# A change to a kernel

A Trainium2 kernel in Tile for eight cores. Each change is traced through the code before it is run; then its result is given, and at the end why.

## The inputs

From the reference program:

~~~python
D_MODEL = 1024
BATCH = 1
SEQ = 256
DEPTH = 2
D_MIX = 2 * D_MODEL
D_SSD = D_MIX // 2
SSD_HEAD_DIM = 64
SSD_HEADS = D_SSD // SSD_HEAD_DIM
SSD_GROUPS = 2
SSD_HEADS_PER_GROUP = SSD_HEADS // SSD_GROUPS
SSD_STATE = 128
SSD_CHUNK = 128
CONV_WIDTH = 4
D_CONV = D_SSD + 2 * SSD_GROUPS * SSD_STATE
D_SGU = D_MIX - D_SSD
SGU_HEAD_DIM = 128
SGU_HEADS = D_SGU // SGU_HEAD_DIM
SGU_CHUNK = 128
D_IN_PROJ = D_SSD + D_CONV + SSD_HEADS + 2 * D_SGU
D_FF = 3584
N_EXPERTS = 8
TOP_K = 2
N_DENSE = (DEPTH + 1) // 2
N_MOE = DEPTH // 2
EPS = 1e-6
kernel_name = 'hymba_style_ssd_gmlp_moe_trunk'
_drawn_inputs = setup_float32
def setup_float32(seed: int = 0) -> dict:
    key = jax.random.key(0)
    ks = jax.random.split(key, 24)
    f32 = jnp.float32
    def nrm(k, shape, scale):
        return jax.random.normal(k, shape, f32) * scale
    def gain(k, shape):
        return 1.0 + 0.02 * jax.random.normal(k, shape, f32)
    dt0 = jnp.exp(jax.random.uniform(ks[5], (DEPTH, SSD_HEADS), f32, np.log(1e-3), np.log(1e-1)))
    dt_bias = dt0 + jnp.log(-jnp.expm1(-dt0))
    a_log = jnp.log(jax.random.uniform(ks[6], (DEPTH, SSD_HEADS), f32, 1.0, 16.0))
    return {
        'x': jax.random.normal(ks[0], (BATCH, SEQ, D_MODEL), f32),
        'norm_mix_g': gain(ks[1], (DEPTH, D_MODEL)),
        'w_in': nrm(ks[2], (DEPTH, D_MODEL, D_IN_PROJ), D_MODEL ** -0.5),
        'conv_w': nrm(ks[3], (DEPTH, CONV_WIDTH, D_CONV), CONV_WIDTH ** -0.5),
        'conv_b': nrm(ks[4], (DEPTH, D_CONV), 0.02),
        'dt_bias': dt_bias,
        'a_log': a_log,
        'd_skip': gain(ks[7], (DEPTH, SSD_HEADS)),
        'ssd_norm_g': gain(ks[8], (DEPTH, D_SSD)),
        'sgu_norm_g': gain(ks[9], (DEPTH, D_SGU)),
        'sgu_norm_b': nrm(ks[10], (DEPTH, D_SGU), 0.02),
        'w_spatial': nrm(ks[11], (DEPTH, SGU_HEADS, SGU_CHUNK, SGU_CHUNK), SGU_CHUNK ** -0.5),
        'b_spatial': gain(ks[12], (DEPTH, SGU_HEADS, SGU_CHUNK)),
        'sgu_out_g': gain(ks[13], (DEPTH, D_SGU)),
        'w_out': nrm(ks[14], (DEPTH, D_MIX, D_MODEL), D_MIX ** -0.5),
        'norm_ffn_g': gain(ks[15], (DEPTH, D_MODEL)),
        'ffn_w_gate': nrm(ks[16], (N_DENSE, D_MODEL, D_FF), D_MODEL ** -0.5),
        'ffn_w_up': nrm(ks[17], (N_DENSE, D_MODEL, D_FF), D_MODEL ** -0.5),
        'ffn_w_down': nrm(ks[18], (N_DENSE, D_FF, D_MODEL), D_FF ** -0.5),
        'moe_w_router': nrm(ks[19], (N_MOE, D_MODEL, N_EXPERTS), D_MODEL ** -0.5),
        'moe_w_gate': nrm(ks[20], (N_MOE, N_EXPERTS, D_MODEL, D_FF), D_MODEL ** -0.5),
        'moe_w_up': nrm(ks[21], (N_MOE, N_EXPERTS, D_MODEL, D_FF), D_MODEL ** -0.5),
        'moe_w_down': nrm(ks[22], (N_MOE, N_EXPERTS, D_FF, D_MODEL), D_FF ** -0.5),
        'final_norm_g': gain(ks[23], (D_MODEL,)),
    }
def setup_float32(seed=0):
    import zlib
    import numpy as np
    out = dict(_drawn_inputs(seed))
    spreads = {}
    factors = {'d_skip': 2.914, 'sgu_norm_g': 4.143, 'sgu_norm_b': 2.927, 'final_norm_g': 2.905}
    for name, (base, spread) in spreads.items():
        noise = np.random.default_rng([zlib.crc32(name.encode()), seed]).standard_normal(out[name].shape)
        drawn = base * np.exp(spread * noise) if base else spread * noise
        out[name] = __import__('jax').numpy.asarray(drawn.astype(out[name].dtype))
    for name, factor in factors.items():
        out[name] = (out[name] * factor).astype(out[name].dtype)
    return out
def setup_inputs():
    return {k: jnp.asarray(v).astype(jnp.bfloat16) for k, v in setup_float32(0).items()}
~~~

## The kernel

This version passes the check below.

~~~python
from concourse import mybir
import concourse.bass as bass
from concourse.masks import make_identity
AX = ("core_a", "core_b", "hbm")
G = [list(range(8))]
bf = mybir.dt.bfloat16
f32 = mybir.dt.float32
i32 = mybir.dt.int32
ALU = mybir.AluOpType
ACT = mybir.ActivationFunctionType
X = mybir.AxisListType.X
EPS = 1e-6
DEPTH_DMA = 4
def input_shard_spec():
    v = (None, AX)
    return {
        "norm_ffn_g": v, "dt_bias": v, "a_log": v, "d_skip": v, "ssd_norm_g": v,
        "sgu_norm_g": v, "sgu_norm_b": v, "sgu_out_g": v,
        "w_spatial": (None, AX, None, None), "b_spatial": (None, AX, None),
        "ffn_w_gate": (None, None, AX), "ffn_w_up": (None, None, AX), "ffn_w_down": (None, AX, None),
        "moe_w_router": (None, AX, None),
        "moe_w_gate": (None, None, None, AX), "moe_w_up": (None, None, None, AX),
        "moe_w_down": (None, None, AX, None),
        "final_norm_g": (AX,),
    }
def kernel(tc, ins, outs):
    nc = tc.nc
    V, S, PE, PL = nc.vector, nc.scalar, nc.tensor, nc.gpsimd
    out = outs[0]
    with (
        tc.sbuf_pool(name="const", bufs=1) as cp,
        tc.sbuf_pool(name="wp", bufs=1) as wp,
        tc.sbuf_pool(name="wk", bufs=1) as wk,
        tc.sbuf_pool(name="sm", bufs=2) as sm,
    ):
        pid = nc.sync.partition_id()
        pida = nc.scalar.partition_id()
        pidv = nc.vector.partition_id()
        SYNC = mybir.DependencyInfo(mybir.DependencyClass.Sync, mybir.DependencyReason.DATA)
        hist = []
        def wload(o, i):
            d = nc.sync.dma_start(out=o, in_=i)
            depth = 8 if len(hist) < 20 else DEPTH_DMA
            if len(hist) >= depth:
                tc.add_manual_dep(d.ins, hist[-depth].ins.name, SYNC, reason="throttle")
            hist.append(d)
            return d
        idb = cp.tile([128, 128], bf, name="idb")
        make_identity(nc, idb[:])
        idf = cp.tile([128, 128], f32, name="idf")
        make_identity(nc, idf[:])
        LT = cp.tile([128, 128], f32, name="LT")
        PL.memset(LT[:], 1.0)
        PL.affine_select(LT[:], LT[:], [[1, 128]], ALU.is_ge, 0.0, base=0, channel_multiplier=-1)
        MN = cp.tile([128, 128], f32, name="MN")
        PL.memset(MN[:], 0.0)
        PL.affine_select(MN[:], MN[:], [[1, 128]], ALU.is_ge, -1e30, base=0, channel_multiplier=-1)
        epsc = cp.tile([128, 1], f32, name="epsc")
        V.memset(epsc[:], EPS)
        dum = cp.tile([128, 1], f32, name="dum")
        ltb = cp.tile([128, 128], bf, name="ltb")
        PL.memset(ltb[:], 1.0)
        PL.affine_select(ltb[:], ltb[:], [[1, 128]], ALU.is_gt, 0.0, base=0, channel_multiplier=-1)
        iota9 = cp.tile([128, 9], f32, name="iota9")
        PL.iota(iota9[:], [[1, 9]], base=0, channel_multiplier=0, allow_small_or_imprecise_dtypes=True)
        iot = cp.tile([128, 512], mybir.dt.float16, name="iot")
        PL.iota(iot[:], [[1, 512]], base=0, channel_multiplier=0, allow_small_or_imprecise_dtypes=True)
        def tabload():
            S.add_instruction(mybir.InstLoadActFuncSet(name=nc.get_next_instruction_name(), ins=[], outs=[], act_func_set_id=6))
        ms = tc.manual_schedule(engines={mybir.EngineType.PE, mybir.EngineType.Activation, mybir.EngineType.DVE})
        ms.__enter__()
        xt = wk.tile([128, 8, 130], f32, name="xt", tag="pay8", bufs=2)[:].rearrange("p a b -> p (a b)")[:, 0:1024].bitcast(bf).rearrange("p (c d) -> p c d", c=2)
        xr = ins["x"][0].rearrange("(c p) d -> p c d", p=128)
        for c in range(2):
            wload(xt[:, c], xr[:, c])
        xs = wk.tile([128, 2, 128], bf, name="xs")
        g0r = cp.tile([16, 128], bf, name="g0r")
        prc = cp.tile([96, 128], bf, name="prc")
        prb = cp.tile([24, 128], bf, name="prb")
        prow = cp.tile([64, 128], bf, name="prow")
        V.memset(prow[:], 0.0)
        S.dma_start(out=g0r[:], in_=ins["norm_mix_g"].rearrange("l (k p) -> (l k) p", p=128))
        S.dma_start(out=prc[:], in_=ins["conv_w"].rearrange("l k (c p) -> (l k c) p", p=128))
        S.dma_start(out=prb[:], in_=ins["conv_b"].rearrange("l (c p) -> (l c) p", p=128))
        tabload()
        ss0 = sm.tile([128, 2], f32, name="ss0")
        junk = wk.tile([128, 1024], bf, name="junk", bufs=1)
        for c in range(2):
            S.activation(junk[:], xt[:, c], ACT.Square, accum_out=ss0[:, c:c + 1])
        bcs = cp.tile([128, 12], bf, name="bcs")
        for i, n in enumerate(("dt_bias", "a_log", "d_skip")):
            PL.dma_start(out=bcs[:, 4 * i:4 * i + 4], in_=ins[n].rearrange("a b -> (a b)").partition_broadcast(128))
        S.dma_start(out=xs[:], in_=xr[:, :, bass.ds(pida * 128, 128)])
        for r, n in ((38, "ssd_norm_g"), (40, "sgu_norm_g"), (42, "sgu_norm_b"), (44, "sgu_out_g"), (46, "norm_ffn_g")):
            PL.dma_start(out=prow[r:r + 2], in_=ins[n][:, :])
        PL.dma_start(out=prow[49:50], in_=ins["final_norm_g"].rearrange("(a b) -> a b", a=1))
        bsB = cp.tile([128, 2, 128], bf, name="bsB")
        PL.dma_start(out=bsB[:], in_=ins["b_spatial"].rearrange("l h i -> (l h i)").partition_broadcast(128).rearrange("p (l i) -> p l i", l=2))
        wsr = cp.tile([128, 2, 128], bf, name="wsr")
        PL.dma_start(out=wsr[:], in_=ins["w_spatial"].rearrange("l h i j -> i (l h) j"))
        wrt = cp.tile([128, 8], bf, name="wrt")
        PL.dma_start(out=wrt[:], in_=ins["moe_w_router"][0])
        win, wout, gu, guf, dn = [], [], [], [], []
        goff = (pid // 4) * 128
        def load_mixer(l):
            w = wp.tile([128, 8, 770], bf, name=f"win{l}", tag="win", bufs=2)
            wi = ins["w_in"][l].rearrange("(k p) f -> p k f", p=128)
            for dst, n, off in ((640, 128, pid * 128 + 3600), (768, 2, pid * 2 + 2560), (512, 128, pid * 128 + 2576), (0, 128, pid * 128 + 1024),
                                (128, 128, goff + 2048), (256, 128, goff + 2304),
                                (384, 128, pid * 128)):
                for kk in ((0, 8),) if n == 2 else ((0, 4), (4, 8)):
                    wload(w[:, kk[0]:kk[1], dst:dst + n], wi[:, kk[0]:kk[1], bass.ds(off, n)])
            win.append(w)
        def load_wout(l):
            w = wp.tile([128, 2, 1024], bf, name=f"wout{l}", tag="wout", bufs=2)
            for i in range(2):
                wload(w[:, i, :], ins["w_out"][l][bass.ds(pid * 128 + 1024 * i, 128), :])
            wout.append(w)
        NG, ND = 4, 3
        gub = [wp.tile([128, 7232], bf, name=f"gub{i}") for i in range(NG)]
        dnb = [wp.tile([128, 4, 1024], bf, name=f"dnb{i}") for i in range(ND)]
        for t in gub:
            V.memset(t[:, 7168:7232], 0.0)
        for t in dnb:
            V.memset(t[64:128, 3], 0.0)
        gsrc = [(ins["ffn_w_gate"][0], ins["ffn_w_up"][0])] + [(ins["moe_w_gate"][0, e], ins["moe_w_up"][0, e]) for e in range(8)]
        dsrc = [ins["ffn_w_down"][0]] + [ins["moe_w_down"][0, e] for e in range(8)]
        def load_gu():
            if len(gu) > 8:
                return
            tf = gub[len(gu) % NG]
            t = tf[:, 0:7168].rearrange("p (k f) -> p k f", k=8)
            for h, src in zip((0, 448), gsrc[len(gu)]):
                r = src.rearrange("(k p) f -> p k f", p=128)
                for kk in range(0, 8, 2):
                    wload(t[:, kk:kk + 2, h:h + 448], r[:, kk:kk + 2, :])
            gu.append(t)
            guf.append(tf)
        def load_dn():
            if len(dn) > 8:
                return
            t, d_ = dnb[len(dn) % ND], dsrc[len(dn)]
            for k in range(3):
                wload(t[:, k], d_[k * 128:k * 128 + 128, :])
            wload(t[0:64, 3], d_[384:448, :])
            dn.append(t)
        load_mixer(0)
        load_wout(0)
        load_gu()
        load_dn()
        load_mixer(1)
        load_wout(1)
        for _ in range(ND - 1):
            load_gu()
            load_dn()
        while len(gu) < NG:
            load_gu()
        oneb = cp.tile([128, 256], bf, name="oneb")
        V.memset(oneb[:], 1.0)
        def newton(v, n, name):
            sh = sm.tile([128, n], i32, name="rsi")
            y = sm.tile([128, n], f32, name="rsy" + name)
            a = sm.tile([128, n], f32, name="rsa")
            def steps():
                V.tensor_scalar(sh[:], v.bitcast(i32), 1, None, op0=ALU.logical_shift_right)
                yield
                V.tensor_scalar(y[:].bitcast(i32), sh[:], -1, 0x5F3759DF, op0=ALU.mult, op1=ALU.add)
                yield
                for _ in range(2):
                    V.tensor_mul(a[:], y[:], y[:])
                    yield
                    V.scalar_tensor_tensor(a[:], a[:], -0.5, v, op0=ALU.mult, op1=ALU.mult)
                    yield
                    V.scalar_tensor_tensor(y[:], a[:], 1.5, y[:], op0=ALU.add, op1=ALU.mult)
                    yield
            return y, steps()
        def rs_act(src, shape, scale, name, pool=None):
            t = (pool or sm).tile(shape, f32, name="rln" + name)
            S.activation(t[:], src, ACT.Ln, scale=scale, bias=epsc[:])
            o = (pool or sm).tile(shape, f32, name="rex" + name)
            S.activation(o[:], t[:], ACT.Exp, scale=-0.5)
            return o
        def table(f):
            if f == ACT.Ln:
                tabload()
            else:
                S.activation(dum[:], epsc[:], f)
        from contextlib import contextmanager
        @contextmanager
        def exchange(*outs):
            with tc.collective(replica_groups=G, shared_outs=[o if isinstance(o, bass.AP) else o[:] for o in outs], sems=len(outs)) as cc:
                left = list(zip(outs, cc.sems))
                def send(src, ag):
                    dst, r = left.pop(0)
                    d_ = dst if isinstance(dst, bass.AP) else dst[:]
                    s_ = src if isinstance(src, bass.AP) else src[:]
                    if ag:
                        cc.remote_dma_broadcast_einops(d_, s_, remote_sem=r, repeat="R p f -> S p R f")
                    else:
                        cc.remote_dma_broadcast_einops(d_, s_, remote_sem=r, rearrange="R p S f -> S p R f")
                    return lambda: cc.wait_inc(r, 16, acquire=[d_])
                yield send
        pp_cm = tc.psum_pool(name="pp", bufs=8)
        pp = pp_cm.__enter__()
        def bank(dt=f32, n=512):
            return pp.tile([128, n], dt, name="ps", tag="ps")
        pb = bank(bf, 1024)
        PE.transpose(pb[:, 0:16], g0r[:], idb[0:16, 0:16])
        g0c = cp.tile([128, 16], f32, name="g0c")
        V.tensor_copy(g0c[:], pb[:, 0:16])
        hT = wk.tile([128, 8, 146], f32, name="hT0", tag="hT", bufs=2)[:].rearrange("p a b -> p (a b)")[:, 0:1024].bitcast(bf).rearrange("p (k t) -> p k t", k=8)
        for c in range(2):
            pxs = [bank(bf, 1024) for _ in range(2)]
            for k in range(8):
                PE.transpose(pxs[k // 4][:, (k % 4) * 128:(k % 4) * 128 + 128], xt[:, c, k * 128:k * 128 + 128], idb[:])
            for h in range(2):
                V.tensor_tensor(hT[:, 4 * h:4 * h + 4, c * 128:c * 128 + 128], pxs[h][:, 0:512].rearrange("p (k t) -> p k t", k=4),
                                g0c[:, 4 * h:4 * h + 4].unsqueeze(2).to_broadcast([128, 4, 128]), op=ALU.mult)
        bcf = cp.tile([128, 12], f32, name="bcf")
        V.tensor_copy(bcf[:], bcs[:])
        pc = cp.tile([128, 64], f32, name="pc")
        pch = cp.tile([128, 64], f32, name="pch")
        dcol = cp.tile([128, 2], f32, name="dcol")
        dg = cp.tile([128, 32, 128], bf, name="dg")
        hres = wk.tile([128, 256], f32, name="hres0", tag="hres", bufs=2)
        wsT = cp.tile([128, 2, 128], bf, name="wsT")
        RR = cp.tile([128, 2, 128], f32, name="R")
        def params0():
            S.activation(bcf[:, 4:8], bcs[:, 4:8], ACT.Exp)
            V.tensor_scalar_mul(bcf[:, 4:8], bcf[:, 4:8], -1.0)
        def params1():
            pb = bank(bf, 1024)
            PE.transpose(pb[:, 0:64], prow[:], idb[0:64, 0:64])
            PE.transpose(pb[:, 64:160], prc[:], idb[0:96, 0:96])
            PE.transpose(pb[:, 160:184], prb[:], idb[0:24, 0:24])
            V.tensor_copy(pc[:], pb[:, 0:64])
            pcv = cp.tile([128, 10, 12], f32, name="pcv")
            V.tensor_copy(pcv[:].rearrange("p a c -> p (a c)"), pb[:, 64:184])
            for i, o in enumerate((pidv, pidv // 4 + 8, pidv // 4 + 10)):
                V.tensor_copy(pc[:, 8 + 8 * i:16 + 8 * i].unsqueeze(2), pcv[:, 0:8, bass.ds(o, 1)])
                V.tensor_copy(pc[:, 32 + 2 * i:34 + 2 * i].unsqueeze(2), pcv[:, 8:10, bass.ds(o, 1)])
            V.tensor_copy(pc[:, 48:49], g0c[:, bass.ds(pidv + 8, 1)])
            dsr = bcf[:, 8:12].rearrange("p (l h) -> p h l", h=2)
            V.tensor_scalar_mul(dcol[0:64], dsr[0:64, 0], 0.5)
            V.tensor_scalar_mul(dcol[64:128], dsr[64:128, 1], 0.5)
            V.tensor_scalar_mul(pch[:], pc[:], 0.5)
        def diags(l, step=lambda: None):
            for i in range(3):
                step()
                for k in range(4):
                    V.tensor_scalar_mul(dg[:, l * 16 + i * 5 + k], idb[:], pc[:, 8 + i * 8 + l * 4 + k:9 + i * 8 + l * 4 + k])
                step()
                V.tensor_scalar_mul(dg[:, l * 16 + i * 5 + 4], idb[:], pc[:, 32 + 2 * i + l:33 + 2 * i + l])
            V.tensor_scalar_mul(dg[:, l * 16 + 15], idb[:], dcol[:, l:l + 1])
        def params2():
            px = bank(bf, 1024)
            for c in range(2):
                PE.transpose(px[:, c * 128:c * 128 + 128], xs[:, c], idb[:])
            S.copy(hres[:], px[:, 0:256])
            pw = bank(bf, 1024)
            for l in range(2):
                PE.transpose(pw[:, l * 128:l * 128 + 128], wsr[:, l], idb[:])
                V.tensor_mul(wsT[:, l], pw[:, l * 128:l * 128 + 128], LT[:])
            pr = bank()
            for l in range(2):
                PE.matmul(pr[:, l * 128:l * 128 + 128], lhsT=oneb[:, 0:128], rhs=wsT[:, l], start=True, stop=True)
                V.scalar_tensor_tensor(RR[:, l], pr[:, l * 128:l * 128 + 128], pc[:, 42 + l:43 + l], bsB[:, l], op0=ALU.mult, op1=ALU.add)
        def gains(l):
            V.tensor_scalar_mul(wout[l][:, 0], wout[l][:, 0], pch[:, 38 + l:39 + l])
            V.tensor_scalar_mul(wout[l][:, 1], wout[l][:, 1], pc[:, 44 + l:45 + l])
        def rows(cols, n, p=None, off=0):
            p = p or bank()
            for j in range(n):
                PE.matmul(p[:, off + j * 128:off + j * 128 + 128], lhsT=cols[:, j:j + 1].to_broadcast([128, 128]), rhs=idf[:], start=True, stop=True)
            return p
        def mixer(l, hT, ssum, hres):
            w = win[l]
            z0 = wk.tile([128, 8, 130], f32, name="z0", tag="z8", bufs=2)
            z1 = wk.tile([128, 8, 130], f32, name="z1", tag="z8", bufs=2)
            vsa = wk.tile([128, 8, 4], f32, name="vsa")
            hTn = wk.tile([128, 1168], f32, name="hTg", tag="hT", bufs=2)[:, 0:1168 if l else 1040].rearrange("p (r f) -> p r f", r=8)
            with exchange(vsa, z0, z1, hTn) as send:
                return mixer_body(l, hT, ssum, hres, w, z0, z1, vsa, hTn, send)
        def mixer_body(l, hT, ssum, hres, w, z0, z1, vsa, hTn, send):
            T = lambda shape, dt, name, bufs=1: wk.tile(shape, dt, name=name, bufs=bufs)
            rs = rs_act(ssum, [128, 2], 1.0 / 1024, "c")
            if l == 0:
                params0()
            pv = bank()
            for c in range(2):
                for k in range(8):
                    PE.matmul(pv[:, c * 256:c * 256 + 130], lhsT=hT[:, k, c * 128:c * 128 + 128], rhs=w[:, k, 640:770], start=k == 0, stop=k == 7)
            if l == 0:
                params1()
            rp = rows(rs, 2)
            rB = T([128, 256], f32, "rB")
            V.tensor_copy(rB[:], rp[:, 0:256])
            if l == 0:
                diags(0)
            def proj(off):
                p = bank()
                for k in range(8):
                    PE.matmul(p[:, 0:256], lhsT=w[:, k, off:off + 128], rhs=hT[:, k, 0:256], start=k == 0, stop=k == 7)
                return p
            dtp = T([128, 4], f32, "dtp")
            for c in range(2):
                V.scalar_tensor_tensor(dtp[:, 2 * c:2 * c + 2], pv[:, c * 256 + 128:c * 256 + 130], rs[:, c:c + 1], bcf[:, 2 * l:2 * l + 2], op0=ALU.mult, op1=ALU.add)
            ab = sm.tile([128, 4], f32, name="ab")
            V.scalar_tensor_tensor(ab[:], dtp[:], -1.0, dtp[:], op0=ALU.mult, op1=ALU.max)
            S.activation(ab[:], ab[:], ACT.Exp, scale=-1.0)
            S.activation(ab[:], ab[:], ACT.Ln, bias=1.0)
            vg = T([128, 2, 128], f32, "vg")
            vst = T([128, 4], f32, "vst")
            for c in range(2):
                S.activation(vg[:, c], pv[:, c * 256:c * 256 + 128], ACT.Gelu, scale=rs[:, c:c + 1], accum_out=vst[:, 2 * c:2 * c + 1])
            pu = proj(512)
            px = proj(0)
            V.scalar_tensor_tensor(dtp[:], dtp[:], 0.0, ab[:], op0=ALU.max, op1=ALU.add)
            da = T([128, 4], f32, "da")
            V.tensor_tensor(da[:].rearrange("p (c h) -> p c h", c=2), dtp[:].rearrange("p (c h) -> p c h", c=2), bcf[:, 4 + 2 * l:6 + 2 * l].unsqueeze(1).to_broadcast([128, 2, 2]), op=ALU.mult)
            us = T([128, 256], f32, "us")
            V.tensor_mul(us[:], pu[:, 0:256], rB[:])
            S.activation(us[:], us[:], ACT.Gelu)
            table(ACT.Tanh if l == 9 else ACT.Exp)
            xp = T([128, 3, 260], bf, "xp")
            V.memset(xp[:, :, 0:3], 0.0)
            for c in range(2):
                jk = sm.tile([128, 128], f32, name="jk", bufs=1)
                V.tensor_tensor_reduce(jk[:], vg[:, c], vg[:, c], 1.0, 0.0, op0=ALU.mult, op1=ALU.add, accum_out=vst[:, 2 * c + 1:2 * c + 2])
            wait_v = send(vst, True)
            V.tensor_mul(xp[:, 0, 3:259], px[:, 0:256], rB[:])
            pcs = bank()
            for j in range(4):
                PE.matmul(pcs[:, j * 128:j * 128 + 128], lhsT=da[:, j:j + 1].to_broadcast([128, 128]), rhs=LT[:], start=True, stop=True)
            pcc = bank()
            PE.matmul(pcc[:, 0:4], lhsT=LT[:], rhs=da[:], start=True, stop=True)
            pB = proj(128)
            pC = proj(256)
            ncs = T([128, 4], f32, "ncs")
            V.tensor_scalar_mul(ncs[:], pcc[:, 0:4], -1.0)
            sg = T([128, 4, 128], f32, "sg")
            for j in range(4):
                V.scalar_tensor_tensor(sg[:, j], pcs[:, j * 128:j * 128 + 128], ncs[:, j:j + 1], MN[:], op0=ALU.add, op1=ALU.add)
            dte = T([128, 2], f32, "dte")
            V.tensor_tensor(dte[:], pcs[:].rearrange("p (j s) -> p j s", j=4)[:, 0:2, 127], ncs[:, 0:2], op=ALU.add)
            V.tensor_mul(xp[:, 1, 3:259], pB[:, 0:256], rB[:])
            DT = T([128, 4, 128], bf, "DT")
            S.activation(DT[:], sg[:], ACT.Exp)
            ecs = T([128, 2, 128], bf, "ecs")
            S.activation(ecs[:], pcs[:, 256:512].rearrange("p (j s) -> p j s", j=2), ACT.Exp)
            S.activation(dte[:], dte[:], ACT.Exp)
            vs = T([128, 4], f32, "vs")
            mu = T([128, 2], f32, "mu")
            va = T([128, 2], f32, "va")
            nm = T([128, 2], f32, "nm")
            rv, nw = newton(va[:], 2, "v")
            def ln_steps():
                wait_v()
                V.tensor_reduce(vs[:], vsa[:].rearrange("p r s -> p s r"), axis=X, op=ALU.add)
                vs2 = vs[:].rearrange("p (c s) -> p s c", s=2)
                yield
                V.tensor_scalar_mul(mu[:], vs2[:, 0], 1.0 / 1024)
                yield
                V.tensor_mul(va[:], mu[:], mu[:])
                yield
                V.scalar_tensor_tensor(va[:], vs2[:, 1], 1.0 / 1024, va[:], op0=ALU.mult, op1=ALU.subtract)
                yield
                V.tensor_scalar(va[:], va[:], 0.0, EPS, op0=ALU.max, op1=ALU.add)
                yield
                yield from nw
                V.scalar_tensor_tensor(nm[:], mu[:], -1.0, rv[:], op0=ALU.mult, op1=ALU.mult)
            ln = ln_steps()
            def step():
                next(ln, None)
            V.tensor_mul(xp[:, 2, 3:259], pC[:, 0:256], rB[:])
            step()
            xc = T([128, 3, 256], bf, "xc")
            def conv(i):
                p = bank()
                for k in range(4):
                    PE.matmul(p[:, 0:256], lhsT=dg[:, l * 16 + i * 5 + k], rhs=xp[:, i, k:k + 256], start=k == 0, stop=False)
                PE.matmul(p[:, 0:256], lhsT=dg[:, l * 16 + i * 5 + 4], rhs=oneb[:, 0:256], start=False, stop=True)
                th = T([128, 256], f32, "th", 2)
                S.activation(th[:], p[:, 0:256], ACT.Tanh, scale=0.5)
                return p, th
            def convout(i, p, th):
                V.scalar_tensor_tensor(xc[:, i], th[:], 1.0, p[:, 0:256], op0=ALU.add, op1=ALU.mult)
            cx = conv(0)
            cB = conv(1)
            if l == 0:
                gains(0)
            convout(0, *cx)
            step()
            pz = proj(384)
            step()
            convout(1, *cB)
            step()
            cC = conv(2)
            dth = T([128, 4], f32, "dth")
            V.tensor_scalar_mul(dth[:], dtp[:], 0.5)
            step()
            dtx = T([128, 2], f32, "dtx")
            V.tensor_mul(dtx[:], dth[:, 0:2], dte[:])
            step()
            zs = T([128, 256], f32, "zs")
            V.tensor_mul(zs[:], pz[:, 0:256], rB[:])
            ptr = bank(bf, 1024)
            for c in range(2):
                PE.transpose(ptr[:, c * 128:c * 128 + 128], xc[:, 0, c * 128:c * 128 + 128], idb[:])
            PE.transpose(ptr[:, 256:384], xc[:, 1, 0:128], idb[:])
            step()
            convout(2, *cC)
            for _ in ln:
                pass
            thz = T([128, 256], f32, "thz")
            S.activation(thz[:], zs[:], ACT.Tanh, scale=0.5)
            pcb = bank()
            for c in range(2):
                PE.matmul(pcb[:, c * 128:c * 128 + 128], lhsT=xc[:, 1, c * 128:c * 128 + 128], rhs=xc[:, 2, c * 128:c * 128 + 128], start=True, stop=True)
            xdt = T([128, 2, 128], bf, "xdt")
            xde = T([128, 128], bf, "xde")
            btk = T([128, 128], bf, "btk")
            for h in range(2):
                S.activation(xde[:, h * 64:h * 64 + 64], ptr[:, h * 64:h * 64 + 64], ACT.Copy, scale=dtx[:, h:h + 1])
            S.activation(btk[:], ptr[:, 256:384], ACT.Copy, scale=0.5)
            for h in range(2):
                for c in range(2):
                    S.activation(xdt[:, c, h * 64:h * 64 + 64], ptr[:, c * 128 + h * 64:c * 128 + h * 64 + 64], ACT.Copy, scale=dth[:, 2 * c + h:2 * c + h + 1])
            ce = T([128, 2, 128], bf, "ce")
            V.scalar_tensor_tensor(ce[:], xc[:, 2, 128:256].unsqueeze(1).to_broadcast([128, 2, 128]), 0.5, ecs[:], op0=ALU.mult, op1=ALU.mult)
            sc = T([128, 4, 128], bf, "sc")
            def scores(c):
                V.scalar_tensor_tensor(sc[:, 2 * c:2 * c + 2], pcb[:, c * 128:c * 128 + 128].unsqueeze(1).to_broadcast([128, 2, 128]), 0.25, DT[:, 2 * c:2 * c + 2], op0=ALU.mult, op1=ALU.mult)
            scores(0)
            scores(1)
            V.scalar_tensor_tensor(zs[:], thz[:], 1.0, zs[:], op0=ALU.add, op1=ALU.mult)
            if l == 0:
                params2()
            pst = bank()
            PE.matmul(pst[:, 0:128], lhsT=btk[:], rhs=xde[:], start=True, stop=True)
            st = T([128, 128], bf, "st")
            V.tensor_copy(st[:], pst[:, 0:128])
            py = bank()
            PE.matmul(py[:, 0:256], lhsT=dg[:, l * 16 + 15], rhs=xc[:, 0], start=True, stop=False, skip_group_check=True)
            for h in range(2):
                o = py[h * 64:h * 64 + 64]
                PE.matmul(o[:, 0:128], lhsT=xdt[:, 0, h * 64:h * 64 + 64], rhs=sc[:, h], start=False, stop=False, skip_group_check=True)
                PE.matmul(o[:, 128:256], lhsT=xdt[:, 1, h * 64:h * 64 + 64], rhs=sc[:, 2 + h], start=False, stop=False, skip_group_check=True)
                PE.matmul(o[:, 128:256], lhsT=st[:, h * 64:h * 64 + 64], rhs=ce[:, h], start=False, stop=True, skip_group_check=True)
            y = T([128, 2, 256], bf, "y")
            sq = T([128, 2, 256], bf, "sq")
            V.tensor_mul(y[:, 0], py[:, 0:256], zs[:])
            vn = T([128, 2, 128], bf, "vn")
            for c in range(2):
                S.activation(vn[:, c], vg[:, c], ACT.Identity, scale=rv[:, c:c + 1], bias=nm[:, c:c + 1])
            pg = bank()
            for c in range(2):
                PE.matmul(pg[:, c * 128:c * 128 + 128], lhsT=vn[:, c], rhs=wsT[:, l], start=True, stop=True)
            S.activation(sq[:, 0], y[:, 0], ACT.Square)
            zz = [z0, z1]
            wz = [None, None]
            def outproj(i, mid=None):
                pay = wk.tile([128, 8, 130], f32, name=f"pay{i}", tag="pay8", bufs=2)
                pw_ = []
                for m2 in range(4):
                    p = bank()
                    for mm in range(2):
                        m = 2 * m2 + mm
                        PE.matmul(p[:, mm * 256:mm * 256 + 256], lhsT=wout[l][:, i, m * 128:m * 128 + 128], rhs=y[:, i], start=True, stop=True)
                    pw_.append(p)
                pss = bank()
                for c in range(2):
                    PE.matmul(pss[:, c:c + 1], lhsT=sq[:, i, c * 128:c * 128 + 128], rhs=oneb[:, 0:1], start=True, stop=True)
                for m2 in range(4):
                    dst = pay[:, 2 * m2:2 * m2 + 2, 0:128].bitcast(bf)
                    src = pw_[m2][:].rearrange("p (a b) -> p a b", a=2)
                    if m2 % 2:
                        S.copy(dst, src)
                    else:
                        V.tensor_copy(dst, src)
                    if m2 == 1 and mid:
                        mid()
                V.tensor_scalar_mul(pay[:, :, 128:130], pss[:, 0:2].unsqueeze(1).to_broadcast([128, 8, 2]), 0.25 if i == 0 else 1.0)
                wz[i] = send(pay, False)
            def sgu_y():
                gt = T([128, 256], f32, "gt")
                V.scalar_tensor_tensor(gt[:].rearrange("p (c i) -> p c i", c=2), pg[:, 0:256].rearrange("p (c i) -> p c i", c=2), pc[:, 40 + l:41 + l], RR[:, l].unsqueeze(1).to_broadcast([128, 2, 128]), op0=ALU.mult, op1=ALU.add)
                V.tensor_mul(y[:, 1], gt[:], us[:])
                S.activation(sq[:, 1], y[:, 1], ACT.Square)
            outproj(0, sgu_y)
            outproj(1)
            table(ACT.Ln)
            hn = wk.tile([128, 256], f32, name="hn", tag="hres", bufs=2)
            for i in range(2):
                z = zz[i]
                wz[i]()
                st_ = sm.tile([128, 2], f32, name="st_")
                V.tensor_reduce(st_[:], z[:, :, 128:130].rearrange("p r s -> p s r"), axis=X, op=ALU.add)
                ry = rs_act(st_[:], [128, 2], 1.0 / 1024, "y")
                p, pr = bank(), bank()
                for r in range(8):
                    PE.matmul(p[:, 0:256], lhsT=idb[:], rhs=z[:, r, 0:128].bitcast(bf), start=r == 0, stop=r == 7)
                    if r == 3:
                        rows(ry, 2, pr)
                rBy = T([128, 256], f32, "rBy")
                S.copy(rBy[:], pr[:, 0:256])
                tt = T([128, 256], f32, "tt")
                V.tensor_mul(tt[:], p[:, 0:256], rBy[:])
                if i == 0:
                    V.tensor_add(hn[:], tt[:], hres[:])
                else:
                    V.tensor_add(hn[:], tt[:], hn[:])
            if l == 0:
                return hn, *share(hn, pc[:, 46:47], hTn, send)
            return hn, *share_tok(hn, hTn, send)
        def share_tok(hn, hTf, send):
            wrg = cp.tile([128, 8], f32, name="wrg")
            V.tensor_scalar_mul(wrg[:], wrt[:], pc[:, 47:48])
            RF = cp.tile([128, 136], f32, name="RF")
            V.memset(RF[:], 0.0)
            V.tensor_copy(RF[:, 0:128], idf[:])
            V.tensor_copy(RF[:, 128:136], wrg[:])
            gffr = bank()
            PE.matmul(gffr[:, 0:128], lhsT=pc[:, 47:48].to_broadcast([128, 128]), rhs=idf[:], start=True, stop=True)
            PE.matmul(gffr[:, 128:256], lhsT=pc[:, 49:50].to_broadcast([128, 128]), rhs=idf[:], start=True, stop=True)
            gB = cp.tile([128, 2, 128], f32, name="gBr")
            V.tensor_copy(gB[:].rearrange("p a b -> p (a b)"), gffr[:, 0:256])
            h3t = wk.tile([128, 2, 128], f32, name="h3t")
            pay = wk.tile([128, 292], bf, name="pay3")
            stt = wk.tile([128, 2, 9], f32, name="stt")
            for c in range(2):
                p = bank()
                PE.matmul(p[:, 0:136], lhsT=hn[:, c * 128:c * 128 + 128], rhs=RF[:], start=True, stop=True)
                V.tensor_mul(pay[:, c * 128:c * 128 + 128], p[:, 0:128], gB[:, 0])
                jk = sm.tile([128, 128], f32, name="jk", bufs=1)
                S.activation(jk[:], p[:, 0:128], ACT.Square, accum_out=stt[:, c, 8:9])
                S.copy(stt[:, c, 0:8], p[:, 128:136])
                S.copy(h3t[:, c], p[:, 0:128])
            V.tensor_copy(pay[:, 256:292].bitcast(f32), stt[:].rearrange("p c s -> p (c s)"))
            send(pay[:].bitcast(f32), True)()
            return hTf, (h3t, gB)
        def share(hn, gcol, hTf, send):
            pay = wk.tile([128, 130], f32, name="pay", bufs=2)
            V.tensor_scalar_mul(pay[:, 0:128].bitcast(bf), hn[:], gcol)
            sq = wk.tile([128, 256], bf, name="hsq")
            S.activation(sq[:], hn[:], ACT.Square)
            ps = bank()
            for c in range(2):
                PE.matmul(ps[:, c:c + 1], lhsT=sq[:, c * 128:c * 128 + 128], rhs=oneb[:, 0:1], start=True, stop=True)
            V.tensor_copy(pay[:, 128:130], ps[:, 0:2])
            send(pay, True)()
            ss = sm.tile([128, 2], f32, name="hss")
            V.tensor_reduce(ss[:], hTf[:, :, 128:130].rearrange("p r s -> p s r"), axis=X, op=ALU.add)
            return hTf.bitcast(bf), ss[:]
        def ffn_up(g, hT, rB, act):
            for m in range(4):
                mw = 64 if m == 3 else 128
                pgu = bank()
                for j in range(2):
                    for k in range(8):
                        PE.matmul(pgu[0:mw, j * 256:j * 256 + 256], lhsT=g[:, k, j * 448 + m * 128:j * 448 + m * 128 + mw], rhs=hT[:, k, 0:256], start=k == 0, stop=k == 7)
                gs = wk.tile([128, 256], f32, name="gs", bufs=2)
                V.tensor_mul(gs[0:mw], pgu[0:mw, 0:256], rB[0:mw])
                sl = wk.tile([128, 256], f32, name="sl", bufs=2)
                S.activation(sl[0:mw], gs[0:mw], ACT.Silu)
                V.tensor_mul(gs[0:mw], pgu[0:mw, 256:512], rB[0:mw])
                V.tensor_mul(act[0:mw, m], gs[0:mw], sl[0:mw])
        hres, hT, ss = mixer(0, hT, ss0[:], hres)
        z = wk.tile([128, 1040], f32, name="z", tag="z8", bufs=2)[:, 0:1024].bitcast(bf).rearrange("p (r t) -> p r t", r=8)
        hTn = wk.tile([128, 1168], f32, name="hTg", tag="hT", bufs=2)[:, 0:1040].rearrange("p (r f) -> p r f", r=8)
        ex = exchange(z, hTn)
        send = ex.__enter__()
        rs = rs_act(ss, [128, 2], 1.0 / 1024, "c")
        table(ACT.Silu)
        rp = rows(rs, 2)
        rB = wk.tile([128, 256], f32, name="rBf")
        V.tensor_copy(rB[:], rp[:, 0:256])
        act = wk.tile([128, 4, 256], bf, name="act", bufs=2)
        ffn_up(gu[0], hT, rB, act)
        table(ACT.Ln)
        diags(1)
        gains(1)
        part = wk.tile([128, 1040], f32, name="part", tag="pay8", bufs=2)[:, 0:1024].bitcast(bf).rearrange("p (r t) -> p r t", r=8)
        for m2 in range(4):
            p = bank()
            for mm in range(2):
                m = 2 * m2 + mm
                for k in range(4):
                    kw = 64 if k == 3 else 128
                    PE.matmul(p[:, mm * 256:mm * 256 + 256], lhsT=dn[0][0:kw, k, m * 128:m * 128 + 128], rhs=act[0:kw, k], start=k == 0, stop=k == 3)
            dst = part[:, 2 * m2:2 * m2 + 2].rearrange("p a b -> p (a b)")
            if m2 % 2:
                S.copy(dst, p[:])
            else:
                V.tensor_copy(dst, p[:])
        load_gu()
        load_dn()
        send(part, False)()
        p = bank()
        for r in range(8):
            PE.matmul(p[:, 0:256], lhsT=idb[:], rhs=z[:, r], start=r == 0, stop=r == 7)
        hn = wk.tile([128, 256], f32, name="hn", tag="hres", bufs=2)
        V.tensor_add(hn[:], p[:, 0:256], hres[:])
        hres = hn
        hT, ss = share(hres, pc[:, 48:49], hTn, send)
        ex.__exit__(None, None, None)
        hres, hTf, (h3t, gB) = mixer(1, hT, ss, hres)
        ms.__exit__(None, None, None)
        hk = hTf.bitcast(bf)
        pp_cm.__exit__(None, None, None)
        pp_cm = tc.psum_pool(name="pm", bufs=1)
        pm = pp_cm.__enter__()
        M8 = [pm.tile([128, 512], f32, name=f"m{i}") for i in range(8)]
        lg = wk.tile([128, 2, 9], f32, name="lg")
        V.tensor_reduce(lg[:].rearrange("p c s -> p (c s)"), hk[:, :, 256:292].bitcast(f32).rearrange("p r s -> p s r"), axis=X, op=ALU.add)
        mx = wk.tile([128, 2, 8], f32, name="mx")
        mi = wk.tile([128, 2, 8], mybir.dt.uint32, name="mi")
        for c in range(2):
            V.max(mx[:, c], lg[:, c, 0:8])
            V.max_index(mi[:, c], mx[:, c], lg[:, c, 0:8])
        mif = wk.tile([128, 2, 2], f32, name="mif")
        V.tensor_copy(mif[:], mi[:, :, 0:2])
        io = iota9[:].unsqueeze(1).unsqueeze(1).to_broadcast([128, 2, 2, 9])
        mb_ = mif[:].unsqueeze(3).to_broadcast([128, 2, 2, 9])
        OH = wk.tile([128, 2, 2, 9], bf, name="OH")
        GT = wk.tile([128, 2, 2, 9], bf, name="GT")
        V.tensor_tensor(OH[:], io, mb_, op=ALU.is_equal)
        V.tensor_tensor(GT[:], io, mb_, op=ALU.is_gt)
        pos = M8[7]
        for c in range(3):
            o = pos[:, c * 9:c * 9 + 9]
            seq = [(oneb[:, 0:128], GT[:, a, b]) for a in range(2) for b in range(2)]
            if c < 2:
                seq += [(ltb[:], OH[:, c, b]) for b in range(2)]
            if c == 1:
                seq += [(oneb[:, 0:128], OH[:, 0, b]) for b in range(2)]
            for q, (a, b) in enumerate(seq):
                PE.matmul(o, lhsT=a, rhs=b, start=q == 0, stop=q == len(seq) - 1)
        offf = wk.tile([128, 9], f32, name="offf")
        V.tensor_copy(offf[:], pos[:, 18:27])
        offi = wk.tile([128, 9], i32, name="offi")
        V.tensor_copy(offi[:], pos[:, 18:27])
        ncf = wk.tile([128, 8], f32, name="ncf")
        V.tensor_sub(ncf[:], offf[:, 1:9], offf[:, 0:8])
        nci = wk.tile([128, 8], i32, name="nci")
        V.tensor_scalar_max(nci[:], ncf[:], 1.0)
        pr_ = wk.tile([128, 2, 2, 9], f32, name="pr_")
        V.tensor_tensor(pr_[:], OH[:], pos[:, 0:18].rearrange("p (c e) -> p c e", c=2).unsqueeze(2).to_broadcast([128, 2, 2, 9]), op=ALU.mult)
        sl4 = wk.tile([128, 2, 2], f32, name="sl4")
        V.tensor_reduce(sl4[:], pr_[:], axis=X, op=ALU.add)
        OB = wk.tile([128, 1024], bf, name="OB", tag="junk", bufs=1)[:].rearrange("p (c s) -> p c s", c=2)
        o2 = wk.tile([128, 2, 512], bf, name="o2")
        for c in range(2):
            V.tensor_scalar(o2[:, c], iot[:], sl4[:, c, 1:2], None, op0=ALU.is_equal)
            V.scalar_tensor_tensor(OB[:, c], iot[:], sl4[:, c, 0:1], o2[:, c], op0=ALU.is_equal, op1=ALU.add)
        rs = rs_act(lg[:, :, 8], [128, 2], 1.0 / 1024, "c")
        htn = wk.tile([128, 8, 146], f32, name="htn", tag="hT", bufs=2)[:].rearrange("p a b -> p (a b)")[:, 0:1024].bitcast(bf).rearrange("p (c k t) -> p c k t", c=2, k=8)
        V.tensor_scalar_mul(htn[:, 0], hk[:, :, 0:128], rs[:, 0:1])
        S.activation(htn[:, 1], hk[:, :, 128:256], ACT.Copy, scale=rs[:, 1:2])
        XT = wp.tile([128, 8, 770], bf, name="XT", tag="win", bufs=2)
        PL.memset(XT[:, :, 512:768], 0.0)
        for k in range(8):
            p = M8[k]
            for c in range(2):
                PE.matmul(p[:], lhsT=htn[:, c, k], rhs=OB[:, c], start=c == 0, stop=c == 1)
            if k % 2:
                S.copy(XT[:, k, 0:512], p[:])
            else:
                V.tensor_copy(XT[:, k, 0:512], p[:])
        dl = wk.tile([128, 2], f32, name="dl")
        V.tensor_sub(dl[:], mx[:, :, 0], mx[:, :, 1])
        V.tensor_mul(dl[:], dl[:], rs[:])
        w2 = wk.tile([128, 2, 2], f32, name="w2")
        for j in range(2):
            S.activation(w2[:, :, j], dl[:], ACT.Sigmoid, scale=1.0 if j == 0 else -1.0)
        GS = wk.tile([128, 4, 256], bf, name="GS")
        for c in range(2):
            V.tensor_scalar(OB[:, c], iot[:], sl4[:, c, 0:1], w2[:, c, 0:1], op0=ALU.is_equal, op1=ALU.mult)
            V.scalar_tensor_tensor(OB[:, c], o2[:, c], w2[:, c, 1:2], OB[:, c], op0=ALU.mult, op1=ALU.add)
        for b in range(4):
            p = M8[4 + b]
            for c in range(2):
                PE.matmul(p[:, c * 128:c * 128 + 128], lhsT=OB[:, c, b * 128:b * 128 + 128], rhs=idb[:], start=True, stop=True)
            V.tensor_copy(GS[:, b], p[:, 0:256])
        nregs, offr = [], []
        for e in range(8):
            nv = nc.values_load(nci[0:1, e:e + 1], engines=[mybir.EngineType.PE], min_val=1, max_val=256)
            sr = PE.shape_register(e)
            PE.move_shape([sr], [[(1, nv)]])
            nregs.append(sr)
            offr.append(nc.values_load(offi[0:1, e:e + 1], engines=[mybir.EngineType.DVE, mybir.EngineType.Activation], min_val=0, max_val=512))
        zo = wp.tile([128, 8, 770], bf, name="zo", tag="win", bufs=2)
        for e in range(8):
            g, d = guf[1 + e], dn[1 + e]
            xe = wp.tile([128, 2, 1024], bf, name="xe", tag="wout", bufs=2)[:].rearrange("p a (b c) -> p (a b) c", b=4)
            V.tensor_copy(xe, XT[:, :, bass.ds(offr[e], 256)])
            act = wk.tile([128, 4, 256], bf, name="act", bufs=2)
            for h in range(2):
                pgt, put = M8[2 * h], M8[2 * h + 1]
                for ps, c0 in ((pgt, 0), (put, 448)):
                    for m in range(2):
                        f = 2 * h + m
                        for k in range(8):
                            PE.matmul(ps[:, m * 256:m * 256 + 256].shape_from_register(nregs[e]), lhsT=g[:, k * 896 + c0 + f * 128:k * 896 + c0 + f * 128 + 128],
                                      rhs=xe[:, k].shape_from_register(nregs[e]), start=k == 0, stop=k == 7)
                sl = wk.tile([128, 512], f32, name="slm", bufs=2)
                S.activation(sl[:], pgt[:], ACT.Silu)
                V.tensor_mul(act[:, 2 * h:2 * h + 2].rearrange("p a b -> p (a b)"), put[:], sl[:])
            for m2 in range(4):
                p = M8[4 + m2]
                for mm in range(2):
                    m = 2 * m2 + mm
                    for k in range(4):
                        PE.matmul(p[:, mm * 256:mm * 256 + 256].shape_from_register(nregs[e]), lhsT=d[:, k, m * 128:m * 128 + 128],
                                  rhs=act[:, k].shape_from_register(nregs[e]), start=k == 0, stop=k == 3)
                dst = zo[:, 2 * m2:2 * m2 + 2, bass.ds(offr[e], 256)]
                src = p[:].rearrange("p (a b) -> p a b", a=2)
                if m2 % 2:
                    S.copy(dst, src)
                else:
                    V.tensor_copy(dst, src)
            load_gu()
            load_dn()
        zr = gub[1][:, 0:4096].rearrange("p (r t) -> p r t", r=8)
        fin = wk.tile([128, 1168], f32, name="fin", tag="hT", bufs=2)[:, 0:1040].rearrange("p (r f) -> p r f", r=8)
        ex = exchange(zr, fin)
        send = ex.__enter__()
        send(zo[:, :, 0:512], False)()
        py = M8[0]
        for b in range(4):
            for r in range(8):
                PE.matmul(py[:, b * 128:b * 128 + 128], lhsT=zr[:, r, b * 128:b * 128 + 128], rhs=idb[:], start=r == 0, stop=r == 7)
        yb = wk.tile([128, 512], bf, name="yb")
        V.tensor_copy(yb[:], py[:])
        pay = wk.tile([128, 2, 130], bf, name="pay4")
        h4 = wk.tile([128, 2, 128], f32, name="h4")
        st4 = wk.tile([128, 2], f32, name="st4")
        for c in range(2):
            p = M8[1 + c]
            for b in range(4):
                PE.matmul(p[:, 0:128], lhsT=GS[:, b, c * 128:c * 128 + 128], rhs=yb[:, b * 128:b * 128 + 128], start=b == 0, stop=b == 3)
            V.tensor_add(h4[:, c], p[:, 0:128], h3t[:, c])
            jk = sm.tile([128, 128], f32, name="jk", bufs=1)
            S.activation(jk[:], h4[:, c], ACT.Square, accum_out=st4[:, c:c + 1])
            V.tensor_mul(pay[:, c, 0:128], h4[:, c], gB[:, 1])
        V.tensor_copy(pay[:, :, 128:130].bitcast(f32), st4[:].unsqueeze(2))
        send(pay[:].bitcast(f32).rearrange("p c f -> p (c f)"), True)()
        ex.__exit__(None, None, None)
        f4 = fin.bitcast(bf).rearrange("p r (c f) -> p r c f", c=2)
        ss = sm.tile([128, 2], f32, name="hss")
        for c in range(2):
            V.tensor_reduce(ss[:, c:c + 1], f4[:, :, c, 128:130].bitcast(f32).rearrange("p r s -> p (r s)"), axis=X, op=ALU.add)
        rs = rs_act(ss[:], [128, 2], 1.0 / 1024, "c")
        o = wk.tile([128, 8, 146], f32, name="o", tag="hT", bufs=2)[:].rearrange("p a b -> p (a b)")[:, 0:1024].bitcast(bf).rearrange("p (c t) -> p c t", c=2)
        for c in range(2):
            V.tensor_scalar_mul(o[:, c].rearrange("p (r f) -> p r f", r=8), f4[:, :, c, 0:128], rs[:, c:c + 1])
            nc.sync.dma_start(out=out[0, c * 128:c * 128 + 128, :], in_=o[:, c])
        pp_cm.__exit__(None, None, None)
~~~

## The check

Each version is built for the chip and then run in the instruction-level simulator with its race detector on. The run must end, and the outputs must be finite and agree with the reference within bounds. A version can fail by a data race, a semaphore race, a deadlock, NaN or inf, wrong values, a read of memory that it has not written, or a refusal by the build. The simulator fills memory that was never written with NaN and refuses most reads of bytes that still belong to an earlier tile. Tile gives a tile its slot at its first write; tiles of one tag take their slots in the order in which the code first writes them, while other ready work may be reordered; a deadlock over slots is found when the kernel is built.

## Change 1, to the kernel above

~~~diff
--- before.py
+++ after.py
@@ -217,7 +217,6 @@
                 V.tensor_tensor(hT[:, 4 * h:4 * h + 4, c * 128:c * 128 + 128], pxs[h][:, 0:512].rearrange("p (k t) -> p k t", k=4),
                                 g0c[:, 4 * h:4 * h + 4].unsqueeze(2).to_broadcast([128, 4, 128]), op=ALU.mult)
         bcf = cp.tile([128, 12], f32, name="bcf")
-        V.tensor_copy(bcf[:], bcs[:])
         pc = cp.tile([128, 64], f32, name="pc")
         pch = cp.tile([128, 64], f32, name="pch")
         dcol = cp.tile([128, 2], f32, name="dcol")
@@ -230,20 +229,14 @@
             V.tensor_scalar_mul(bcf[:, 4:8], bcf[:, 4:8], -1.0)
         def params1():
             pb = bank(bf, 1024)
-            PE.transpose(pb[:, 0:64], prow[:], idb[0:64, 0:64])
-            PE.transpose(pb[:, 64:160], prc[:], idb[0:96, 0:96])
-            PE.transpose(pb[:, 160:184], prb[:], idb[0:24, 0:24])
-            V.tensor_copy(pc[:], pb[:, 0:64])
+            PE.transpose(pb[:, 0:96], prc[:], idb[0:96, 0:96])
+            PE.transpose(pb[:, 96:120], prb[:], idb[0:24, 0:24])
             pcv = cp.tile([128, 10, 12], f32, name="pcv")
-            V.tensor_copy(pcv[:].rearrange("p a c -> p (a c)"), pb[:, 64:184])
+            V.tensor_copy(pcv[:].rearrange("p a c -> p (a c)"), pb[:, 0:120])
             for i, o in enumerate((pidv, pidv // 4 + 8, pidv // 4 + 10)):
                 V.tensor_copy(pc[:, 8 + 8 * i:16 + 8 * i].unsqueeze(2), pcv[:, 0:8, bass.ds(o, 1)])
                 V.tensor_copy(pc[:, 32 + 2 * i:34 + 2 * i].unsqueeze(2), pcv[:, 8:10, bass.ds(o, 1)])
             V.tensor_copy(pc[:, 48:49], g0c[:, bass.ds(pidv + 8, 1)])
-            dsr = bcf[:, 8:12].rearrange("p (l h) -> p h l", h=2)
-            V.tensor_scalar_mul(dcol[0:64], dsr[0:64, 0], 0.5)
-            V.tensor_scalar_mul(dcol[64:128], dsr[64:128, 1], 0.5)
-            V.tensor_scalar_mul(pch[:], pc[:], 0.5)
         def diags(l, step=lambda: None):
             for i in range(3):
                 step()
@@ -251,8 +244,17 @@
                     V.tensor_scalar_mul(dg[:, l * 16 + i * 5 + k], idb[:], pc[:, 8 + i * 8 + l * 4 + k:9 + i * 8 + l * 4 + k])
                 step()
                 V.tensor_scalar_mul(dg[:, l * 16 + i * 5 + 4], idb[:], pc[:, 32 + 2 * i + l:33 + 2 * i + l])
+            if l == 0:
+                dsr = bcf[:, 8:12].rearrange("p (l h) -> p h l", h=2)
+                V.tensor_scalar_mul(dcol[0:64], dsr[0:64, 0], 0.5)
+                V.tensor_scalar_mul(dcol[64:128], dsr[64:128, 1], 0.5)
             V.tensor_scalar_mul(dg[:, l * 16 + 15], idb[:], dcol[:, l:l + 1])
         def params2():
+            pb = bank(bf, 1024)
+            PE.transpose(pb[:, 0:64], prow[:], idb[0:64, 0:64])
+            V.tensor_copy(pc[:, 38:48], pb[:, 38:48])
+            V.tensor_copy(pc[:, 49:50], pb[:, 49:50])
+            V.tensor_scalar_mul(pch[:, 38:48], pc[:, 38:48], 0.5)
             px = bank(bf, 1024)
             for c in range(2):
                 PE.transpose(px[:, c * 128:c * 128 + 128], xs[:, c], idb[:])
@@ -285,18 +287,16 @@
             T = lambda shape, dt, name, bufs=1: wk.tile(shape, dt, name=name, bufs=bufs)
             rs = rs_act(ssum, [128, 2], 1.0 / 1024, "c")
             if l == 0:
+                params1()
+                V.tensor_copy(bcf[:], bcs[:])
                 params0()
             pv = bank()
             for c in range(2):
                 for k in range(8):
                     PE.matmul(pv[:, c * 256:c * 256 + 130], lhsT=hT[:, k, c * 128:c * 128 + 128], rhs=w[:, k, 640:770], start=k == 0, stop=k == 7)
-            if l == 0:
-                params1()
             rp = rows(rs, 2)
             rB = T([128, 256], f32, "rB")
             V.tensor_copy(rB[:], rp[:, 0:256])
-            if l == 0:
-                diags(0)
             def proj(off):
                 p = bank()
                 for k in range(8):
@@ -318,6 +318,8 @@
             V.scalar_tensor_tensor(dtp[:], dtp[:], 0.0, ab[:], op0=ALU.max, op1=ALU.add)
             da = T([128, 4], f32, "da")
             V.tensor_tensor(da[:].rearrange("p (c h) -> p c h", c=2), dtp[:].rearrange("p (c h) -> p c h", c=2), bcf[:, 4 + 2 * l:6 + 2 * l].unsqueeze(1).to_broadcast([128, 2, 2]), op=ALU.mult)
+            if l == 0:
+                diags(0)
             us = T([128, 256], f32, "us")
             V.tensor_mul(us[:], pu[:, 0:256], rB[:])
             S.activation(us[:], us[:], ACT.Gelu)
@@ -388,6 +390,7 @@
             cx = conv(0)
             cB = conv(1)
             if l == 0:
+                params2()
                 gains(0)
             convout(0, *cx)
             step()
@@ -434,8 +437,6 @@
             scores(0)
             scores(1)
             V.scalar_tensor_tensor(zs[:], thz[:], 1.0, zs[:], op0=ALU.add, op1=ALU.mult)
-            if l == 0:
-                params2()
             pst = bank()
             PE.matmul(pst[:, 0:128], lhsT=btk[:], rhs=xde[:], start=True, stop=True)
             st = T([128, 128], bf, "st")
~~~

### Trace

1. The diff, hunk by hunk.
- Hunk 1 removes `V.tensor_copy(bcf[:], bcs[:])` before `params0` is defined.
- Hunk 2 changes `params1`. The `prow` transpose, the full `pc` copy, `dcol` and `pch` leave. `prc` and `prb` transposes move to bank columns 0:96 and 96:120, and `pcv` reads 0:120.
- Hunk 3 puts `dcol` in `diags` under `l == 0`. `params2` gains one bank, the `prow` transpose, and copies to `pc[:, 38:48]`, `pc[:, 49:50]` and `pch[:, 38:48]`.
- Hunk 4 runs `params1`, the `bcf` copy and `params0` before `pv`; `diags(0)` leaves the place after `rB`.
- Hunk 5 puts `diags(0)` after `da`.
- Hunks 6 and 7 move `params2` from after `scores(1)` to just before `gains(0)`.

2. Is `bcf` written before each reader? In `mixer_body` at l = 0 the order is `params1()`, `V.tensor_copy(bcf[:], bcs[:])`, `params0()`. `params0` has ScalarE write `Exp(bcs)` over columns 4:8, after the copy and ordered by the tile dependency, and VectorE then scales those columns by -1. The readers come later: `dtp` takes 0:2, `da` takes 4:6, and `dcol` takes 8:12. At l = 1, `dtp` and `da` read 2:4 and 6:8, which the same instructions wrote. The value chain equals the old one.

3. Are the `params1` columns right? `prc` is [96,128], so its transpose fills 96 columns; `prb` is [24,128] and fills 24. Together they make 120 = 10*12, matching `pcv` [128,10,12]. The old code copied 64:184, the same 120 values. For i = 0, 1, 2 the first copies write `pc` 8:16, 16:24 and 24:32; the second ones write 32:34, 34:36 and 36:38. The last copy writes 48. The transposes write bf16 into a bf16 bank with even counts and starts at bytes 0 and 192, so each pair of slots is an aligned word, the condition the Trainium skill's PSUM page gives for a PE transpose of 2-byte elements.

4. Which columns of `pc` are no longer written? The union is 8:38 and 48 from `params1`, then 38:48 and 49 from `params2`. Columns 0:8 and 50:64 stay unwritten. Does any read touch them?
- `diags` reads 8+8i+4l+k: at i=0, l=0, k=0 that is 8; at i=1, l=1, k=0 it is 20; at i=2, l=1, k=3 it is 31. Its bias read 32+2i+l ends at 37.
- `gains` reads `pch` 38 or 39 and `pc` 44 or 45.
- `params2` reads 42 and 43; `sgu_y` reads 40 and 41.
- `share` takes 46 or 48, and `share_tok` takes 47 and 49.
No read spans 0:8 or 50:64. The old `pch` multiply over all of `pc` is gone; the new one covers 38:48 only, whose source was written two lines before it. So no unwritten byte is read.

5. Does overwriting go wrong? The old `pc` copy came first and laid zeros under 8:38 before the convolution copies. The new `params2` copy runs after `params1`, but it names 38:48 and 49:50, so it leaves 8:38 and 48 intact. The split around 48 is what protects the `g0c` value that the second `share` needs.

6. Are the narrow PSUM reads legal? `pb[:, 38:48]` starts at byte 76 and `pb[:, 49:50]` at byte 98 of a bf16 bank. Byte 98 is not a multiple of 4. The Trainium skill's PSUM page says VectorE reads any dtype at a multiple of its element size, and that a bf16 read at a 2-byte-aligned address returned right values. The outputs are fp32 in SBUF. All 64 columns of that bank region are filled by the `prow` transpose, whose source was zeroed by `V.memset(prow[:], 0.0)` before the row DMAs.

7. Does `diags(0)` at its new place come late for a user? It reads `pc` from `params1` and computes `dcol` before `V.tensor_scalar_mul(dg[:, l * 16 + 15], ...)`. The two `dcol` writes cover partitions 0:64 and 64:128 with two columns each, so the column for l = 1 exists when `diags(1)` runs without rewriting it. The first `dg` readers are in `conv(0)`, much later in program order; `py` reads slot 15 later still. The PE waits on those writes as tile dependencies.

8. Is `gains(0)` fed? It now follows `params2()` directly, where `V.tensor_scalar_mul(pch[:, 38:48], pc[:, 38:48], 0.5)` sits. `wout[0]` is scaled before `outproj(0)`. Had the old position of `params2` been kept, `pch` would have been unwritten there; the move closes that.

9. Can the eight `ps` banks deadlock under the program order of PE, ScalarE and VectorE? At the new `params2`, `pv`, `rp`, `pu`, `px`, `pcs`, `pcc`, `pB` and `pC` have had their last reads issued earlier. The live banks are the two of `cx` and `cB`, still needed by `convout`. `params2` adds `pb`, `px`, `pw`, `pr`: 6 of 8. Numbering `cx` as n: `cB` n+1, `params2` n+2 to n+5, `pz` n+6, `cC` n+7, `ptr` n+8. Even with strict rotation `ptr` takes the bank of `cx`, whose reader `convout(0)` is before `ptr`; `pcb` at n+9 takes that of `cB`, read by `convout(1)`, also earlier. `pst` at n+10 takes that of `pb`, already copied.

10. Does the earlier `params2` close a cycle between engines? Its `pr` matmul waits for VectorE's `wsT`, and VectorE has already passed the first `step()`, which holds `wait_v()`. That wait needs each core's `send(vst, True)`, whose inputs come from `vg`, `pv` and `jk`, all earlier than `conv(0)`. The PE work before it needs neither `wsT` nor `hres`. ScalarE's `S.copy(hres[:], ...)` follows the two `Tanh` calls and waits only on the `xs` transposes. `xs`, `wsr`, `prow` and `bsB` are loaded by DMAs issued before the mixer.

11. Does the early `params1` block? PE waits for `prc` and `prb`, issued on the ScalarE queue just after `g0r` and before the first `Square`. VectorE waits for those transposes, then copies `bcf`; ScalarE's `params0` waits for that copy. Nothing in `params1` waits for ScalarE compute or for `pv`, so the chain runs one way.

12. Do the moved tiles change slots? `hres0` is written earlier but remains the first writer of tag `hres`; the next is `hn` after the exchanges. `wsT`, `RR`, `pcv`, `dcol` are single tiles in `cp` with unchanged sizes.

13. Weighing: every moved read has an earlier writer, and banks and queues keep slack. The riskiest new access is the partial fill of `pc` with readers in `share` and `share_tok`; `V.tensor_copy(pc[:, 38:48], pb[:, 38:48])` and its neighbour for column 49 close it. The forecast is that the version passes with unchanged values.

Verdict before the run: it passes the check (chance of passing: 92 in 100).

### Result

The version passed the check.

## Why change 1 passed

A near version read memory that it had not written, or went out of bounds:

~~~text
concourse.bass_interp.WorkerFailure: Worker process crashed during simulation: 1 (exit code 1), 2 (exit code 1), 3 (exit code 1), 4 (exit code 1), 5 (exit code 1), 6 (exit code 1), 7 (exit code 1), 8 (exit code 1)
Worker 1 raised RuntimeError: Attempt to read data for sbuf tensor pc_303 (id: 42) accessed memory that's partially uninitialized
(The other workers' errors are in this exception's `raised`, and on stderr.)
~~~

From that version to this one:

~~~diff
--- before.py
+++ after.py
@@ -255,5 +255,5 @@
             V.tensor_copy(pc[:, 38:48], pb[:, 38:48])
             V.tensor_copy(pc[:, 49:50], pb[:, 49:50])
-            V.tensor_scalar_mul(pch[:], pc[:], 0.5)
+            V.tensor_scalar_mul(pch[:, 38:48], pc[:, 38:48], 0.5)
             px = bank(bf, 1024)
             for c in range(2):
~~~

The easiest place to break is `pc`. In the old `params1`, `V.tensor_copy(pc[:], pb[:, 0:64])` filled all 64 columns before `V.tensor_scalar_mul(pch[:], pc[:], 0.5)` read them. The change drops that full copy. `params1` now writes columns 8:38 and 48, and `params2` adds 38:48 and 49. That is 42 columns; 0:8 and 50:64, 22 columns, have no writer.

The near version kept the full-width multiply in `params2`, so it read those 22 columns. Its message names `pc_303` as "partially uninitialized". The only line that differs is that multiply, so the pair is pinned. This version reads `pc[:, 38:48]`, which `V.tensor_copy(pc[:, 38:48], pb[:, 38:48])` filled two lines before. The rule comes from the check: a version can fail by a read of memory that it has not written, and this `V.tensor_scalar_mul` made one.

Narrowing the output is safe because the only readers of `pch`, in `gains`, take columns 38 and 39. Calling `params2()` directly before `gains(0)` supplies them. Every other `pc` reader stays within 8:50. Splitting the copy around column 48 also keeps the `g0c` value written by `params1`, since row 48 of `prow` is zero; a copy across it was not run.

The trace in hindsight. The forecast was right. Step 4 decided it: it listed the unwritten columns 0:8 and 50:64, checked the readers against them, and noted that the new multiply covers 38:48 only. The near version's run confirms that a wider read there fails. Step 13 put the weight on the readers in `share` and `share_tok`, while the near version broke at the `pch` multiply, which step 4 had already closed. The pass settles the bank rotation of step 9, since a deadlock over slots is found when the kernel is built, and for the simulator the cross-engine order of steps 10 and 11. For the chip it settles nothing of that order. No step's conclusion is found false. Step 10 is loose in two details: `jk` is only the discarded product of the reduction that fills `vst`, not an input of the send; and `wait_v()` itself holds no engine, so it is the `V.tensor_reduce` over `vsa` after it that waits for the count.

To carry over. When a full-width fill of a tile is split into partial column writes, list the columns still without a writer and check every later read of the whole tile, including one whose surplus results nobody uses.
